# Two-layer modulated token mixer (attention, convolution, Fourier, pooling) with gated FFN

A Trainium2 kernel in Tile, and a series of changes to it. Each change is traced through the code, then its result is given.

For each of two layers, mix_phase normalises and modulates x into hi and lo operand tiles, runs attention, convolution, Fourier and pooling branches into M, and projects M back onto x; ffn then applies a gated feed-forward block, in layer 0 with a seven-product block scheme over Operands tiles. Most matmuls take three products of rounded and remainder parts on the tensor engine into PSUM tags pt, pf and pb, while the vector and scalar engines evacuate and normalise and, with GPSIMD, split weights. Weights stream through wp in the order of queue, activations use alp's 28 slots, and x and other fixed buffers have their own tags in up. Python generators interleave the convolution taps, modulation matmuls and projections with attention. Dependencies between tile accesses order the engines, and tiles sharing a tag take its slots in code order.

## The inputs

The reference program's inputs, by name, type and shape:

~~~text
x: float32 [1, 512, 1024]
c: float32 [1, 1024]
ctx: float32 [1, 256, 1024]
c_ctx: float32 [1024]
w_mod: float32 [2, 1024, 6144]
b_mod: float32 [2, 6144]
g_norm1: float32 [2, 1024]
g_norm2: float32 [2, 1024]
w_in: float32 [2, 1024, 1536]
q_norm_g: float32 [2, 64]
k_norm_g: float32 [2, 64]
w_fourier: float32 [2, 256, 256]
conv_dw_w: float32 [2, 31, 256]
conv_dw_b: float32 [2, 256]
conv_ln_g: float32 [2, 256]
conv_ln_b: float32 [2, 256]
w_conv_pw: float32 [2, 256, 256]
w_pool: float32 [2, 4, 64, 64]
pool_scale: float32 [2, 256]
w_out: float32 [2, 1024, 1024]
w_ffn_in: float32 [2, 1024, 5632]
w_ffn_out: float32 [2, 2816, 1024]
~~~

## The kernel

This version passes the check below. Parts that the changes do not touch are left out, as marked.

~~~python
import math
from collections import namedtuple
from contextlib import ExitStack
import numpy as np
import concourse.bass as bass
import concourse.tile as tile
from concourse import mybir
from concourse._compat import with_exitstack
from concourse.masks import make_identity
F32 = mybir.dt.float32
F32R = mybir.dt.float32r
AF = mybir.ActivationFunctionType
ALU = mybir.AluOpType
AX = mybir.AxisListType
PSUM = bass.MemoryType.PSUM
P = 128
NL, NC = 512, 256
T = NL + NC
D = 1024
KD = D // P
DEPTH = 2
HD = 64
NQ, NKV = 4, 2
CONVW = 31
PADC = CONVW // 2
DFF = 2816
NF = DFF // P
WINDOWS = (2, 4, 8, 16)
EPS = 1e-6
OFF_K, OFF_F, OFF_C, OFF_P, D_IN = 256, 512, 768, 1280, 1536
LAT, CTX = slice(0, NL), slice(NL, T)
V_G1, V_G2, V_BM, V_DB, V_LG, V_LB, V_PS, V_TAP, V_QG, V_KG, NV = \
    0, 8, 16, 64, 66, 68, 70, 72, 134, 198, 262
Pace = namedtuple("Pace", "cols taps0 step0 taps side fill share side_n")
FAST = (True, False)
PACE = (Pace(12, 6, 3, 2, 4, 3.0, 0.7, 10), Pace(8, 10, 2, 2, 2, 3.0, 0.3, 8))
@with_exitstack
def kernel_body(ctx: ExitStack, tc: tile.TileContext, xT, ctxT, vec, cst, dft,
                                w_mod, w_in, w_fourier, w_conv_pw, w_pool, w_out, w_ffn_in,
                                w_ffn_out, outT):
    nc = tc.nc
    dve, act, pool, pe = nc.vector, nc.scalar, nc.gpsimd, nc.tensor
    cp = ctx.enter_context(tc.tile_pool(name="cp", bufs=1))
    up = ctx.enter_context(tc.tile_pool(name="up", bufs=1))
    alp = ctx.enter_context(tc.tile_pool(name="alp", bufs=28))
    wp = ctx.enter_context(tc.tile_pool(name="wp", bufs=11))
    tp = ctx.enter_context(tc.tile_pool(name="tp", bufs=4))
    dp = ctx.enter_context(tc.tile_pool(name="dp", bufs=1, space=bass.MemoryType.DRAM))
    pp = ctx.enter_context(tc.tile_pool(name="pp", bufs=2, space=PSUM))
    sp = ctx.enter_context(tc.tile_pool(name="sp", bufs=2))
    tags = {f"x{k}": (768, 1) for k in range(KD)}
    tags.update(g0=(816, 1), g1=(816, 1), c0=(784, 1), c1=(784, 1), a1=(784, 1),
                b0=(792, 1), b1=(792, 1), pr=(784, 3), t=(792, 4))
    def U(name, tag, dt=F32):
        w, n = tags[tag]
        return up.tile([P, w], dt, tag=tag, name=name, bufs=n)
    def AL(name, dt=F32R):
        return alp.tile([P, T], dt, tag="al", name=name)
    def W(name, dt=F32R):
        return wp.tile([P, 1024], dt, tag="w", name=name)
    def AT(name, dt=F32):
        return tp.tile([P, T], dt, tag="at", name=name)
    def RAW(name):
        return W(name, F32)
    flip = [0]
    def PT(name):
        return pp.tile([P, 512], F32, tag="pt", name=name)
    def PF(name):
        return pp.tile([P, 512], F32, tag="pf", name=name)
    def PA(name):
        flip[0] ^= 1
        return (PT, PF)[flip[0]](name)
    def PB(name):
        return pp.tile([P, 1024], F32, tag="pb", name=name)
    def S(name):
        return sp.tile([P, 256 if name == "me" else 32], F32, tag=name, name=name, bufs={"st": 4}.get(name))
    def b32(ap):
        return ap.bitcast(F32)
    def sub_lo(eng, out, full, hi):
        eng.tensor_tensor(out=out, in0=full, in1=b32(hi), op=ALU.subtract)
    vt = cp.tile([P, DEPTH * NV + 16], F32, name="vt")
    act.dma_start(out=vt, in_=vec)
    cs = cp.tile([P, cst.shape[1]], F32, name="cs")
    ident = cp.tile([P, P], F32, name="ident")
    make_identity(nc, ident)
    sel = cp.tile([P, 2], F32, name="sel")
# ... lines 87 to 89 left out
    ones = cp.tile([P, P], F32, name="ones")
    pool.memset(ones, 1.0)
    epst = cp.tile([P, 1], F32, name="epst")
    pool.memset(epst, EPS)
    ropec = cs[:, 0:256].rearrange("p (a d) -> p a d", a=4)
    ropes = cs[:, 256:512].rearrange("p (a d) -> p a d", a=4)
# ... lines 96 to 98 left out
    invw = cs[:, 800:802]
    def vcol(l, off, n=1):
        return vt[:, l * NV + off:l * NV + off + n]
    act.dma_start(out=cs, in_=cst)
    x = [None] * KD
    xsp = dp.tile([KD, P, NL], F32, name="xsp")
    def load_x(k, lat, ctx_=None):
        x[k] = U(f"x{k}", f"x{k}")
        nc.sync.dma_start(out=x[k][:, LAT], in_=lat[k])
        if ctx_ is not None:
            nc.sync.dma_start(out=x[k][:, CTX], in_=ctx_[k])
    scp = cp.tile([P, KD, 32], F32, name="scp")
    pool.memset(scp, 0.0)
    act.activation(out=scp[:, :, 0:2],
                   in_=vt[:, DEPTH * NV:].rearrange("p (s k) -> p k s", s=2), func=AF.Silu)
    modT = [cp.tile([P, 48, 2], F32, name=f"mod{l}") for l in range(DEPTH)]
    aT = [cp.tile([P, 2, KD, 2], F32, name=f"a{l}") for l in range(DEPTH)]
    rtab = [None] * 4
    gsw = [cp.tile([P, 4, HD], F32, name="gs")] * DEPTH
    def behind(i, j):
        tc.add_manual_dep(i.ins, j.ins.name, mybir.DependencyInfo(
            mybir.DependencyClass.NoSync, mybir.DependencyReason.DATA), reason="order")
    gate = [None]
    last_pe = [None]
    def mm(*a, **kw):
        i = last_pe[0] = pe.matmul(*a, **kw)
        if gate[0] is not None:
            behind(i, gate[0])
            gate[0] = None
    def tr(*a):
        i = last_pe[0] = pe.transpose(*a)
        if gate[0] is not None:
            behind(i, gate[0])
            gate[0] = None
    def chain(*gs):
        for g in gs:
            yield from g
    queue, ready = [], {}
    lo_eng, sum_eng, tsum_eng = [dve], [dve], [dve]
    def split(raw, n, name):
        hi, lo = W(name + "h"), W(name + "l")
        act.copy(out=hi[:, :n], in_=raw[:, :n])
        sub_lo(lo_eng[0], lo[:, :n], raw[:, :n], hi[:, :n])
        return hi, lo
    def load(src, name, n=1024):
        raw = RAW(name)
        nc.sync.dma_start(out=raw[:, :n].rearrange("p (a b) -> p a b", b=src.shape[2]), in_=src)
        return split(raw, n, name)
    def rows(ap):
        return ap.rearrange("(k p) c -> p k c", p=P)
    def load_conv(wi, b, h):
        raw = RAW("wc")
        v = raw.rearrange("p (k j c) -> p k j c", k=4, j=2)
        for j in range(2):
            o = OFF_C + 256 * j + 128 * b
            nc.sync.dma_start(out=v[:, :, j, :], in_=rows(wi[512 * h:512 * h + 512, o:o + 128]))
        return split(raw, 1024, "wc")
    def load_small(l):
        raw = RAW("sm")
        nc.sync.dma_start(out=raw[:, 0:512].rearrange("p (a b) -> p a b", a=2), in_=rows(w_conv_pw[l]))
        pool.memset(raw[:, 512:768], 0.0)
        for g in range(4):
            b, h = g // 2, g % 2
            nc.sync.dma_start(out=raw[64 * h:64 * h + 64, 512 + 128 * b + 64 * h:512 + 128 * b + 64 * h + 64],
                              in_=w_pool[l, g])
        return split(raw, 768, "sm")
    def load_fold(l):
        raw = W("wf", F32)
        nc.sync.dma_start(out=raw[:, 0:512].rearrange("p (a b) -> p a b", a=2), in_=rows(w_fourier[l]))
        hi, lo = W("fwh"), W("fwl")
        for i, bd in enumerate((cosbd, sinbd)):
            ps = PF("fold")
            for b in range(2):
                mm(ps[:, 256 * b:256 * b + 256], bd, raw[:, 256 * b:256 * b + 256], start=True, stop=True)
            act.copy(out=hi[:, 512 * i:512 * i + 512], in_=ps)
            sub_lo(dve, lo[:, 512 * i:512 * i + 512], ps, hi[:, 512 * i:512 * i + 512])
        return hi, lo
    def load_dft(l):
        raw = RAW("dft")
        nc.sync.dma_start(out=raw, in_=dft)
        return split(raw, 1024, "dft")
    def load_ff(l, c):
        raws = []
        for o, i in ((0, 0), (0, 1), (DFF, 1), (DFF, 0)):
            raw = AT("ff")[:, 0:512]
            nc.sync.dma_start(out=raw.rearrange("p (a b) -> p a b", b=P), in_=rows(w_ffn_in[l][512 * i:512 * i + 512, o + P * c:o + P * c + P]))
            raws.append(raw)
        a1, a2, g2, g1 = raws
        ops = {}
        def cut(nm, full):
            w = ops[nm] = W("f" + nm)
            hi, lo = w[:, 0:512], w[:, 512:1024]
            act.copy(out=hi, in_=full)
            sub_lo(lo_eng[0], lo, full, hi)
        def comb(out, in0, in1, op):
            sum_eng[0].tensor_tensor(out=out, in0=in0, in1=in1, op=op)
        cut("a11", a1)
        cut("a12", a2)
        cut("a22", g2)
        comb(g2, g1, g2, ALU.add)
        comb(g1, a1, g1, ALU.subtract)
        comb(a1, g2, a1, ALU.subtract)
        comb(a2, a2, a1, ALU.subtract)
        for nm, full in (("s2", a1), ("s3", g1), ("s1", g2), ("s4", a2)):
            cut(nm, full)
        return ops
    for l in range(DEPTH):
        wi = w_in[l]
        for kp in range(4):
            queue.append((("qkv", l, kp), lambda wi=wi, kp=kp: load(rows(wi[256 * kp:256 * kp + 256, 0:OFF_F]), "wq")))
        for b in range(2):
            for h in range(2):
# ... lines 211 to 218 left out
        for m in range(KD):
            queue.append((("o", l, m), lambda l=l, m=m: load(rows(w_out[l][:, 128 * m:128 * m + 128]), "wo")))
        def ff(c, l=l):
            queue.append((("ff", l, c), lambda: load_ff(l, c)))
        def fa(c, l=l):
            queue.append((("fa", l, c), lambda: load(rows(w_ffn_in[l][:, 128 * c:128 * c + 128]), "fa")))
            queue.append((("fg", l, c), lambda: load(rows(w_ffn_in[l][:, DFF + 128 * c:DFF + 128 * c + 128]), "fg")))
        def fo(c, l=l):
            queue.append((("fo", l, c), lambda: load(rows(w_ffn_out[l][128 * c:128 * c + 128, :]), "fo")))
# ... lines 228 to 243 left out
    def fetch(key, more=0):
        if not order:
            order.update({k: i for i, (k, _) in enumerate(queue)})
        while issued[0] < min(order[key] + 1 + more, len(queue)):
            k, f = queue[issued[0]]
            issued[0] += 1
            ready[k] = f()
    def need(key):
        fetch(key, ahead[0])
        return ready.pop(key)
    def mm3(out, wh, wl, xh, xl, first, last):
        mm(out, wh, xh, start=first, stop=False)
        mm(out, wh, xl, start=False, stop=False)
        mm(out, wl, xh, start=False, stop=last)
    def scaled_gain(l, i, k0, k1):
        sc = modT[l][:, 8 + 24 * i + k0:8 + 24 * i + k1, :]
        g = vcol(l, (V_G1, V_G2)[i] + k0, k1 - k0).unsqueeze(2).to_broadcast([P, k1 - k0, 2])
        dve.scalar_tensor_tensor(out=aT[l][:, i, k0:k1, :], in0=sc, scalar=1.0, in1=g, op0=ALU.add, op1=ALU.mult)
    def mod_pairs(l, q0, q1, mix=True):
        def fetch_w(q):
            raws = []
            for k in range(0, KD if q < q1 else 0, 4 if mix else 3):
                raw = W("wm", F32) if mix else U("wm", "pr")
                n = min(KD - k, 4 if mix else 3)
                nc.sync.dma_start(out=raw[:, 0:256 * n].rearrange("p (k c) -> p k c", k=n),
                                  in_=rows(w_mod[l, P * k:P * k + P * n, 256 * q:256 * q + 256]))
                raws += [raw[:, 256 * i:256 * i + 256] for i in range(n)]
            return raws
        def finish(q, me):
            ps = PF("mods")
            for c in range(2):
                tr(ps[:, 128 * c:128 * c + 128], me[:, 128 * c:128 * c + 128], ident)
            m2 = modT[l][:, 2 * q:2 * q + 2, :]
            dve.tensor_reduce(out=m2, in_=ps[:, 0:256].rearrange("p (c g w) -> p c w g", c=2, g=4)[:, :, 0:2, :], axis=AX.X, op=ALU.add)
            dve.tensor_tensor(out=m2, in0=m2, in1=vcol(l, V_BM + 2 * q, 2).unsqueeze(2).to_broadcast([P, 2, 2]), op=ALU.add)
            if q // 4 in (1, 4):
                scaled_gain(l, q // 12, 2 * q % 8, 2 * q % 8 + 2)
        raws = fetch_w(q0)
        yield 0
        prev = None
        for q in range(q0, q1):
            ps = PF("mod")
            for k in range(KD):
                g = k % 4
                mm(ps[32 * g:32 * g + 32, 0:256], scp[:, k, :], raws[k],
                   start=k < 4, stop=k >= 4, tile_position=(0, 32 * g))
            raws = fetch_w(q + 1)
            if prev is not None:
                finish(*prev)
            me = S("me")
            act.copy(out=me[:, 0:256], in_=ps[:, 0:256])
            prev = q, me
            yield 1.0
        finish(*prev)
    def quarter_load(l, q):
        out = []
        for k in range(KD):
            if q % 2 == 0:
                if k % 2 == 0:
                    raw = W("wm", F32)
                v = raw[:, 512 * (k % 2):512 * (k % 2) + 512]
            else:
                v = AL("wm", F32)[:, 0:512] if k in (4, 5) else U("wm", ("g0", "g1", "c0", "c1", "", "", "b0", "b1")[k])[:, 0:512]
# ... lines 307 to 309 left out
        return out
    def quarter(l, q, raws):
        mes = []
        for j in range(2):
# ... lines 314 to 330 left out
    class Norm:
        def __init__(self, nm, direct=KD - 2):
            self.direct = direct
            if direct:
                self.acc = [U("acc" + nm, "b0") if nm == "b" else AL("acc" + nm, F32), U("acd" + nm, "a1")]
            self.seen = set()
            self.R = {}
            self.ps = {}
            self.late = []
            self.applied = set()
# ... lines 341 to 363 left out
        def rstd(self, sl):
            n = sl.stop - sl.start
            if self.direct:
                ps = PF("ssq")
                terms = [a[:, sl] for a in self.acc] + [t[:, 0:n] for z, t in self.late if z == sl]
                self.late = [z for z in self.late if z[0] != sl]
                for i, t in enumerate(terms):
                    mm(ps[:, 0:n], ones, t, start=i == 0, stop=i == len(terms) - 1)
            else:
                ps = self.ps[sl.start]
            R = U("R", "pr")
            act.activation(out=R[:, 0:n], in_=ps[:, 0:n], func=AF.Sqrt, scale=1.0 / D, bias=epst)
            dve.reciprocal(out=R[:, 0:n], in_=R[:, 0:n])
            self.R[sl.start] = R
        def apply(self, l, i, k, sl, s, A):
            if (k, sl.start) in self.applied:
                return
            self.applied.add((k, sl.start))
            n = sl.stop - sl.start
            R = self.R[sl.start]
            t = U("xt", "t")
            hi = A.h(k, sl)
            shift = modT[l][:, 24 * i + k, s:s + 1]
            dve.scalar_tensor_tensor(out=t[:, 0:n], in0=x[k][:, sl], scalar=aT[l][:, i, k, s:s + 1],
                                     in1=R[:, 0:n], op0=ALU.mult, op1=ALU.mult)
            act.activation(out=hi, in_=t[:, 0:n], func=AF.Identity, bias=shift)
            dve.scalar_tensor_tensor(out=A.l(k, sl), in0=t[:, 0:n], scalar=shift, in1=b32(hi),
                                     op0=ALU.add, op1=ALU.subtract)
        def full(self, l, i, k, pieces, dst):
            o, R = pieces[0][0].start, self.R[pieces[0][0].start]
            n = pieces[-1][0].stop - o
# ... lines 395 to 402 left out
    class Acts:
        def __init__(self, nm, ctx_=True):
            self.lt = [[AL(f"{nm}{i}{k}") for k in range(KD)] for i in "hl"]
        def at(self, i, k, sl):
            return self.lt[i][k][:, sl]
        def h(self, k, sl):
            return self.at(0, k, sl)
        def l(self, k, sl):
            return self.at(1, k, sl)
    class Operands:
        def __init__(self, n):
            self.n = n
            self.t, self.f1, self.f2 = {}, {}, {}
        def tile_(self, nm, k):
            if (nm, k) not in self.t:
                self.t[nm, k] = AL(f"{nm}{k}")
            return self.t[nm, k]
        def h(self, nm, k):
            return self.tile_(nm, k)[:, 0:self.n]
        def l(self, nm, k):
            return self.tile_(nm, k)[:, self.n:2 * self.n]
        def cut(self, nm, k, full, eng=None):
            act.copy(out=self.h(nm, k), in_=full)
            sub_lo(eng or dve, self.l(nm, k), full, self.h(nm, k))
        def first(self, norm, l, k, half):
            k, low = k % 4, k >= 4
            if not low:
                self.f2[k] = U("bf", "b1") if k == 0 else U("bf", "pr") if k == 1 else AL("bf", F32)
            full = self.f2[k][:, self.n * low:self.n * (low + 1)]
            norm.full(l, 1, k + 4 * low, half, full)
            self.cut("b21" if low else "b11", k, full)
        def second(self, norm, l, half):
            n = self.n
            for k in range(4):
                f = self.f1[k] = AL("bf", F32)
                norm.full(l, 1, k, half, f[:, 0:n])
                self.cut("b12", k, f[:, 0:n])
            for k in range(4):
                b12, b22 = self.f1[k][:, 0:n], self.f1[k][:, n:2 * n]
                b11, b21 = self.f2[k][:, 0:n], self.f2[k][:, n:2 * n]
                norm.full(l, 1, 4 + k, half, b22)
                self.cut("b22", k, b22)
                for out, in0, in1 in ((b11, b12, b11), (b12, b22, b12), (b22, b22, b11), (b21, b21, b22)):
                    tsum_eng[0].tensor_tensor(out=out, in0=in0, in1=in1, op=ALU.subtract)
        def third(self):
            n = self.n
            for nm, o in (("t2", n), ("t3", 0)):
                for k in range(4):
                    self.cut(nm, k, self.f1[k][:, o:o + n])
            for k in (2, 3, 0, 1):
                for nm, o in (("t1", 0), ("t4", n)):
                    self.cut(nm, k, self.f2[k][:, o:o + n])
# ... lines 455 to 479 left out
    def rope(t, na, nh, a0, i):
# ... lines 481 to 491 left out
        dve.tensor_tensor(out=t[:, 0:w], in0=t[:, 0:w], in1=t2[:, 0:w], op=ALU.add)
    def ctx_gain(t, c0, n, i, l):
        v = t[:, c0:c0 + n * HD].rearrange("p (g d) -> p g d", d=HD)
        dve.tensor_tensor(out=v, in0=v, in1=gsw[l][:, 2 * i:2 * i + 1, :].to_broadcast([P, n, HD]), op=ALU.mult)
    def mix_phase(l, norm, A, filler):
        pace = PACE[l]
        last = l == DEPTH - 1
        NCH = 4 if last else 6
        streams = [LAT] if last else [LAT, CTX]
        lo_eng[0] = pool
        A = A or Acts("xn")
# ... lines 503 to 527 left out
        def qpos(i):
            return (i // 2, (i % 2) * 256) if i < 4 else (i - 4, 512)
# ... lines 530 to 539 left out
        def tap(b, j):
            return vcol(l, V_TAP + CONVW * b + j)
# ... lines 542 to 572 left out
        def pull(n):
            for _ in range(n):
                next(taps, None)
# ... lines 576 to 622 left out
                def cols(out, j, sl):
                    for k in range(KD):
                        if k == 4:
                            yield 0.005 * (sl.stop - sl.start)
                        c = slice((k % 4) * 256 + 128 * j, (k % 4) * 256 + 128 * j + 128)
                        mm3(out, ws[k // 4][0][:, c], ws[k // 4][1][:, c], A.h(k, sl), A.l(k, sl), k == 0, k == KD - 1)
# ... lines 629 to 651 left out
        def u_at(i):
            j, o = (i // 2, 256 * (i % 2)) if i < 4 else (i - 4, 512)
            return usb[j][:, o:o + 256]
        ubs = [U(f"ub{b}", f"b{b}") for b in range(2)]
        M = Acts("mx", ctx_=not last)
# ... lines 657 to 721 left out
        def hl(t, nm):
            h, lo = AL(nm + "h"), AL(nm + "l")
            act.copy(out=h[:, 0:512], in_=t[:, 0:512])
            sub_lo(dve, lo[:, 0:512], t[:, 0:512], h[:, 0:512])
            return h, lo
        def fourier_prep():
# ... lines 728 to 736 left out
            if not last:
                C = W("fc", F32)[:, 0:512]
# ... lines 739 to 743 left out
        def fourier():
# ... lines 745 to 748 left out
            def mmf(out, h, lo, c, t, first, fin):
                cc, tt = slice(c, c + 128), slice(256 * t, 256 * t + 256)
                mm(out, h[:, cc], th[:, tt], start=first, stop=False)
                mm(out, h[:, cc], tl[:, tt], start=False, stop=False)
                mm(out, lo[:, cc], th[:, tt], start=False, stop=fin)
            G = []
# ... lines 755 to 790 left out
            G = []
# ... lines 792 to 802 left out
            for o in range(2):
                ps = PF("fo")
                for b in range(2):
                    for i in range(2):
                        c = slice(512 * i + 256 * b + 128 * o, 512 * i + 256 * b + 128 * o + 128)
                        g = slice(256 * i, 256 * i + 256)
                        mm3(ps[:, 0:256], fh[:, c], fl[:, c], G[b][0][:, g], G[b][1][:, g], b + i == 0, b + i == 2)
                pv = ps[:, 0:256].rearrange("p (k n) -> p k n", k=2)
                ov = lambda a: a.rearrange("p (n k) -> p k n", k=2)
                act.activation(out=ov(M.h(2 + o, CTX)), in_=pv, func=AF.Copy, scale=math.sqrt(2.0))
                dve.scalar_tensor_tensor(out=ov(M.l(2 + o, CTX)), in0=pv, scalar=math.sqrt(2.0),
                                         in1=ov(b32(M.h(2 + o, CTX))), op0=ALU.mult, op1=ALU.subtract)
                yield 1.3
        at = [U("at1", "x5") if j else AL("at0", F32) for j in range(2)]
        qTs = {}
        def make_qT(i):
            j, o = qpos(i)
            st = AT("qst", F32R)
            src = qsb[j][:, o:o + 256].rearrange("p (h d) -> p h d", h=4)
            sv = lambda a: a[:, 0:512].rearrange("p (h s d) -> p h s d", h=4, s=2)
            act.copy(out=sv(st)[:, :, 0, :], in_=src)
            dve.tensor_tensor(out=sv(st)[:, :, 1, :], in0=src, in1=sv(b32(st[:, 0:512]))[:, :, 0, :], op=ALU.subtract)
            ps = PT("qT")
            for h in range(NQ):
                tr(ps[:, P * h:P * h + P], b32(st[:, P * h:P * h + P]), ident)
            qTs[i] = AT("qT", F32R)
            act.copy(out=qTs[i][:, 0:512], in_=ps[:, 0:512])
        class Tile:
            def __init__(self, q, h):
                self.q, self.h, self.kv = q, h, h // 2
                self.nk = 2 if q >= 4 else 6
                self.k0 = 6 - self.nk
            def soft(self):
                if self.q not in qTs:
                    make_qT(self.q)
                ps = PB("S")
                lhs = qTs[self.q][:, P * self.h:P * self.h + P]
                kw, k0 = P * self.nk, P * self.k0
                for c0 in range(0, kw, 512):
                    c1 = min(kw, c0 + 512)
                    mm(ps[:, c0:c1], lhs, K1[self.kv][:, k0 + c0:k0 + c1], start=True, stop=False)
                    mm(ps[:, c0:c1], lhs, K2[self.kv][:, k0 + c0:k0 + c1], start=False, stop=True)
                st = S("st")
                dve.tensor_reduce(out=st[:, 0:1], in_=ps[:, 0:kw], axis=AX.X, op=ALU.max, negate=True)
                pr = self.pr = U("pr", "pr")
                act.activation(out=pr[:, 0:kw], in_=ps[:, 0:kw], func=AF.Exp, bias=st[:, 0:1], accum_out=st[:, 1:2])
                dve.reciprocal(out=st[:, 2:3], in_=st[:, 1:2])
                act.activation(out=pr[:, 0:kw], in_=pr[:, 0:kw], func=AF.Copy, scale=st[:, 2:3])
            def flip(self, pair):
                self.pt = AT("pt")
                for j, (c0, n) in enumerate(((0, 2),) if self.nk == 2 else ((0, 4), (4, 2))):
                    pt = PT("PT")
                    for c in range(n):
                        tr(pt[:, P * c:P * c + P], self.pr[:, P * (c0 + c):P * (c0 + c) + P], ident)
                    dst = self.pt[:, P * c0:P * (c0 + n)]
                    if j:
                        dve.tensor_copy(out=dst, in_=pt[:, 0:P * n])
                    else:
                        act.copy(out=dst, in_=pt[:, 0:P * n])
                if self.h % 2 == 0:
                    return
                po = PT("pv")
                for c in range(self.nk):
                    v = vsb[:, P * (self.k0 + c) + 64 * self.kv:P * (self.k0 + c) + 64 * self.kv + 64]
                    for g in range(2):
                        mm(po[64 * g:64 * g + 64, 0:P], v, pair[g].pt[:, P * c:P * c + P], start=c == 0, stop=c == self.nk - 1,
                           tile_position=(0, 64 * g))
                act.copy(out=at[self.kv][:, P * self.q:P * self.q + P], in_=po[:, 0:P])
        def mix_at():
            for kv in range(2):
                for sl in streams:
                    act.copy(out=M.h(kv, sl), in_=at[kv][:, sl])
                    sub_lo(dve, M.l(kv, sl), at[kv][:, sl], M.h(kv, sl))
        def conv_out():
            zt = [U(f"zt{j}", f"g{j}") for j in range(2)]
# ... lines 878 to 934 left out
        ending = [False]
        tiles = [Tile(q, h) for q in range(NCH) for h in range(NQ)]
        other = chain(cols, pool_cols(), token_major("u", range(NCH), lambda i, ps: act.copy(out=u_at(i), in_=ps[:, 0:256]), PF),
                      fourier_prep(), pool_mix(), tail())
        owed = [0.0]
        def fill(n):
            owed[0] += n
            gate[0] = last_pe[0]
            while owed[0] > 0:
                c = next(other, None)
                if c is None:
                    owed[0] = 0
                    break
                owed[0] -= c
            gate[0] = None
        pull(pace.taps0)
        for i in range(len(tiles) + 2):
            if i < len(tiles):
                tiles[i].soft()
            next(filler, None)
            fill(pace.fill * pace.share)
            if i >= 2:
                tiles[i - 2].flip(tiles[i - 3:i - 1])
            fill(pace.fill * (1 - pace.share))
            if i >= pace.step0:
                pull(pace.taps)
                for _ in range(pace.side):
                    next(side, None)
        pull(99)
        gate[0] = None
        mix_at()
        for _ in other:
            pass
        ahead[0] = 0
        n2 = Norm("b")
        HA, HB = slice(0, 256), slice(256, 512)
        order = (6, 7, 2, 3, 0, 1, 4, 5)
        def part(m, w, sl, ps, ks=order):
            for k in ks:
                mm3(ps, w[0][:, P * k:P * k + P], w[1][:, P * k:P * k + P], M.h(k, sl), M.l(k, sl), k == order[0], k == order[-1])
        def adds(m, half, ps):
            for sl, s in half:
                dve.scalar_tensor_tensor(out=x[m][:, sl], in0=ps[:, sl.start - half[0][0].start:sl.stop - half[0][0].start],
                                         scalar=modT[l][:, 16 + m, s:s + 1], in1=x[m][:, sl], op0=ALU.mult, op1=ALU.add)
            n2.square(m, whole(half))
        def whole(half):
            return slice(half[0][0].start, half[-1][0].stop)
        def proj(m, w, half, ps):
            ps = ps[:, 0:whole(half).stop - whole(half).start]
            part(m, w, whole(half), ps)
            adds(m, half, ps)
# ... lines 986 to 1020 left out
        A = Operands(whole(first).stop) if FAST[l] else Acts("xf", not last)
# ... lines 1022 to 1032 left out
    def ffn(l, norm, first, second, A, filler):
# ... lines 1034 to 1037 left out
        def glu(c, pa_, pg, sl):
            hh, hlo = h[c]
            n = sl.stop - sl.start
            t = U("ht", "t")
            act.activation(out=t[:, 0:n], in_=pa_, func=AF.Silu)
            dve.tensor_tensor(out=t[:, 0:n], in0=t[:, 0:n], in1=pg, op=ALU.mult)
            act.copy(out=hh[:, sl], in_=t[:, 0:n])
            sub_lo(dve, hlo[:, sl], t[:, 0:n], hh[:, sl])
        def newh(c):
            if FAST[l] and c == NF - 1:
                h[c] = (AL("hh"), AL("hl"))
                return
            tg = ("g", "c", "b")[c % 3]
            h[c] = (U("hh", tg + "0", F32R), U("hl", tg + "1", F32R))
        def fast_first():
            ws = [need(("fa", l, 0)), need(("fg", l, 0)), need(("fa", l, 1)), need(("fg", l, 1))]
            n = A.n
            for c in range(2):
                newh(c)
            for z in range(2):
                if z == 0:
                    pbs = [PB("ag") for _ in range(2)]
                    out = [pbs[i // 2][:, 512 * (i % 2):512 * (i % 2) + n] for i in range(4)]
                else:
                    out = [PA("ag")[:, 0:n] for i in range(4)]
                    A.second(norm, l, second)
                for pair in ((0, 1), (2, 3)) if z else ((0, 1, 2, 3),):
                    for k in range(KD):
                        nm = f"b{1 + k // 4}{1 + z}"
                        for i in pair:
                            mm3(out[i], ws[i][0][:, P * k:P * k + P], ws[i][1][:, P * k:P * k + P], A.h(nm, k % 4), A.l(nm, k % 4),
                                k == 0, k == KD - 1)
                for c in range(2):
                    glu(c, out[2 * c], out[2 * c + 1], slice(n * z, n * z + n))
            A.third()
        def fast(c, ops):
            n = A.n
            banks = []
            def product(w, b):
                if not banks:
                    pb = PB("ag")
                    banks.extend((pb[:, 0:n], pb[:, 512:512 + n]))
                out = banks.pop(0)
                for k in range(4):
                    mm3(out, ops[w][:, P * k:P * k + P], ops[w][:, 512 + P * k:512 + P * k + P], A.h(b, k), A.l(b, k), k == 0, k == 3)
                return out
            def add(out, ps, other):
                dve.tensor_tensor(out=out, in0=ps, in1=other, op=ALU.add)
            s_, g_, cu, y_ = (U(nm, "t") for nm in ("hs", "hg", "hc", "hy"))
            hh, hlo = h[c]
            lo_, hi_ = slice(0, n), slice(n, 2 * n)
            def close(w):
                act.activation(out=s_[:, w], in_=s_[:, w], func=AF.Silu)
                dve.tensor_tensor(out=s_[:, w], in0=s_[:, w], in1=g_[:, w], op=ALU.mult)
                act.copy(out=hh[:, w], in_=s_[:, w])
                sub_lo(dve, hlo[:, w], s_[:, w], hh[:, w])
            act.copy(out=cu[:, lo_], in_=product("a11", "b11"))
            add(s_[:, lo_], product("a12", "b21"), cu[:, lo_])
            add(cu[:, hi_], product("s2", "t2"), cu[:, lo_])
            add(y_[:, lo_], product("s3", "t3"), cu[:, hi_])
            p5 = product("s1", "t1")
            add(g_[:, hi_], p5, y_[:, lo_])
            add(y_[:, hi_], p5, cu[:, hi_])
            add(g_[:, lo_], product("a22", "t4"), y_[:, lo_])
            close(lo_)
            banks[:] = [PA("agl")[:, 0:n]]
            add(s_[:, hi_], product("s4", "b22"), y_[:, hi_])
            close(hi_)
        def fast_steps():
            nxt = None
            fast_first()
            for s in range(1, ns):
                fin = s == ns - 1
                newh(2 * s)
                fast(2 * s, need(("ff", l, 2 * s)))
                if fin:
                    newh(2 * s + 1)
                    fast(2 * s + 1, need(("ff", l, 2 * s + 1)))
                wo = [need(("fo", l, 2 * s - 2)), need(("fo", l, 2 * s - 1))]
                if fin:
                    wl = [need(("fo", l, NF - 2)), need(("fo", l, NF - 1))]
                    for sl, st in streams:
                        out_step(s - 1, sl, st, wo, False)
                        out_step(s, sl, st, wl, True)
                        if not last:
                            n1.rstd(sl)
                            if st == 0:
                                for _ in filler:
                                    pass
                                nxt = Acts("xn")
                                for k in range(2):
                                    n1.apply(l + 1, 0, k, sl, st, nxt)
                else:
                    for sl, st in streams:
                        out_step(s - 1, sl, st, wo, False)
                    newh(2 * s + 1)
                    fast(2 * s + 1, need(("ff", l, 2 * s + 1)))
                next(filler, None)
            return nxt
        def first_step():
            ws = [need(("fa", l, 0)), need(("fg", l, 0)), need(("fa", l, 1)), need(("fg", l, 1))]
            for c in range(2):
                newh(c)
            for sl, s in first + second:
                n = sl.stop - sl.start
                wide = n == 512
                if wide or last and sl is first[0][0]:
                    pbs = [PB("ag") for _ in range(2)]
                    out = [pbs[i // 2][:, 512 * (i % 2):512 * (i % 2) + n] for i in range(4)]
                elif last:
                    out = [PA("ag")[:, 0:n] for i in range(4)]
                else:
                    pbs = [PA("ag") for _ in range(2)]
                    out = [pbs[i // 2][:, 256 * (i % 2):256 * (i % 2) + n] for i in range(4)]
                for k in range(KD):
                    norm.apply(l, 1, k, sl, s, A)
                if wide or last:
                    for k in range(KD):
                        for i in range(4):
                            mm3(out[i], ws[i][0][:, P * k:P * k + P], ws[i][1][:, P * k:P * k + P],
                                A.h(k, sl), A.l(k, sl), k == 0, k == KD - 1)
                else:
                    for i in range(4):
                        for k in range(KD):
                            mm3(out[i], ws[i][0][:, P * k:P * k + P], ws[i][1][:, P * k:P * k + P],
                                A.h(k, sl), A.l(k, sl), k == 0, k == KD - 1)
                for c in range(2):
                    glu(c, out[2 * c], out[2 * c + 1], sl)
        def ag(c, sl, ws):
            n = sl.stop - sl.start
            if n == 512:
                ps = PB("ag")
            else:
                ps = PA("agc")
            for i in range(2):
                for k in range(KD):
                    mm3(ps[:, n * i:n * i + n], ws[i][0][:, P * k:P * k + P], ws[i][1][:, P * k:P * k + P],
                        A.h(k, sl), A.l(k, sl), k == 0, k == KD - 1)
            glu(c, ps[:, 0:n], ps[:, n:2 * n], sl)
        def out_step(s, sl, st, ws, fin):
            n = sl.stop - sl.start
            for m in range(KD):
                ps = PA("fo")
                for j, c in enumerate((2 * s, 2 * s + 1)):
                    hh, hlo = h[c]
                    mm3(ps[:, :n], ws[j][0][:, P * m:P * m + P], ws[j][1][:, P * m:P * m + P], hh[:, sl], hlo[:, sl], j == 0, j == 1)
                dve.scalar_tensor_tensor(out=x[m][:, sl], in0=ps[:, :n], scalar=modT[l][:, 40 + m, st:st + 1], in1=x[m][:, sl],
                                         op0=ALU.mult, op1=ALU.add)
                if fin and not last:
                    n1.square(m, sl)
                    if st == 0:
                        nc.sync.dma_start(out=xsp[m], in_=x[m][:, sl])
                if fin and last:
                    nc.sync.dma_start(out=outT[m], in_=x[m][:, sl])
        streams = [(LAT, 0)] if last else [(LAT, 0), (CTX, 1)]
        ns = NF // 2
        nxt = None
        if FAST[l]:
            nxt = fast_steps()
        else:
            first_step()
        for s in range(1, 1 if FAST[l] else ns):
            fin = s == ns - 1
            wa = [need(("fa", l, 2 * s)), need(("fg", l, 2 * s))]
            newh(2 * s)
            for sl, st in streams:
                ag(2 * s, sl, wa)
            wo = [need(("fo", l, 2 * s - 2)), need(("fo", l, 2 * s - 1))]
            if not fin:
                for sl, st in streams:
                    out_step(s - 1, sl, st, wo, False)
            wb = [need(("fa", l, 2 * s + 1)), need(("fg", l, 2 * s + 1))]
            newh(2 * s + 1)
            if fin:
# ... lines 1212 to 1215 left out
                out_step(s, LAT, 0, wo, True)
                if not last:
                    n1.rstd(LAT)
                    ag(2 * s + 1, CTX, wb)
                    out_step(s, CTX, 1, wo, True)
                    n1.rstd(CTX)
            else:
                for sl, st in streams:
                    ag(2 * s + 1, sl, wb)
            next(filler, None)
        for _ in filler:
            pass
        return n1, nxt
    lo_eng[0] = pool
    norm = Norm("s", 0)
    for k in range(KD):
        load_x(k, xT)
    quarters = [quarter_load(0, 0)]
    fetch(("qkv", 0, 0))
    for k in range(KD):
        nc.sync.dma_start(out=x[k][:, CTX], in_=ctxT[k])
    quarters.append(quarter_load(0, 1))
    fetch(("qkv", 0, 1))
    quarter(0, 0, quarters.pop(0))
    ahead[0] = 0
    for k in range(KD):
        norm.square(k, LAT)
    norm.rstd(LAT)
    A = Acts("xn")
    norm.apply(0, 0, 0, LAT, 0, A)
    for k in range(KD):
        norm.square(k, CTX)
    norm.rstd(CTX)
    for l in range(DEPTH):
        nxt = mix_phase(l, norm, A, mod_pairs(l, 8, 24))
        filler = mod_pairs(1, 0, 8, False) if l == 0 else iter(())
        norm, A = ffn(l, *nxt, filler)
def _constants():
    f32 = np.float32
    t = np.arange(NL)
    nf = HD // 4
    inv = (f32(10000.0) ** (-np.arange(nf, dtype=f32) / f32(nf))).astype(f32)
    row = (t // 64).astype(f32)
    col = (t % 64).astype(f32)
    ang = np.concatenate([row[:, None] * inv, col[:, None] * inv], axis=-1)
    cos = np.repeat(np.cos(ang), 2, axis=1).astype(f32)
    sin = np.repeat(np.sin(ang), 2, axis=1).astype(f32) * np.tile(np.array([-1, 1], f32), HD // 2)
    tok = lambda a: a.reshape(4, P, HD).transpose(1, 0, 2).reshape(P, 256)
    j = np.arange(HD)
    w = 2 * np.pi * np.outer(j, j) / HD
    bd = np.zeros((P, 2, P))
    for i in range(2):
        sl = slice(64 * i, 64 * i + 64)
        bd[sl, 0, sl] = np.cos(w)
        bd[sl, 1, sl] = -np.sin(w)
    edge = np.ones((P, 2, 2, 8), f32)
    invw = np.zeros((P, 2), f32)
    n = 256
    tt = np.arange(n)
    for g, win in enumerate(WINDOWS):
        cnt = np.clip(tt - win // 2 + win, 0, n) - np.clip(tt - win // 2, 0, n)
        pr = slice(64 * (g % 2), 64 * (g % 2) + 64)
        edge[pr, g // 2, 0] = win / cnt[:8]
        edge[pr, g // 2, 1] = win / cnt[-8:]
        invw[pr, g // 2] = 1.0 / win
    cst = np.concatenate([tok(cos), tok(sin), bd.reshape(P, 256), edge.reshape(P, 32), invw], axis=1).astype(f32)
    p, k1 = np.arange(P)[:, None], np.arange(P)[None, :]
    blocks = []
    for k2 in (0, 2, 1):
        a = 2 * np.pi * ((4 * k1 + k2) * p % NL) / NL
        blocks += [np.cos(a), np.sin(a)]
    blocks += [-blocks[5], blocks[4]]
    dft = np.concatenate(blocks, axis=1) / math.sqrt(NL * HD)
    return np.ascontiguousarray(cst), np.ascontiguousarray(dft.astype(f32))
# ... lines 1290 to 1300 left out
_WEIGHTS = ['w_mod', 'w_in', 'w_fourier', 'w_conv_pw', 'w_pool', 'w_out', 'w_ffn_in', 'w_ffn_out']
def kernel(**inputs):
# ... lines 1303 to 1315 left out
    for name, a in ins.items():
        arrays[f"in_{name}_dram"] = a
        args.append(nc.dram_tensor(f"in_{name}_dram", a.shape, mybir.dt.from_np(a.dtype), kind="ExternalInput").ap())
    args.append(nc.dram_tensor("out_0_dram", (KD, P, NL), F32, kind="ExternalOutput").ap())
# ... lines 1320 to 1325 left out
~~~

## The check

Each version is built for the chip and then run in the instruction-level simulator with its race detector on. The run must end, and the outputs must be finite and agree with the reference within bounds. A version can fail by a data race (a PSUM bank conflict among them), a semaphore race, a deadlock, NaN or inf, wrong values, a read of memory that it has not written, or a refusal by the build. The simulator fills memory that was never written with NaN and refuses most reads of bytes that still belong to an earlier tile. Tile gives a tile its slot at its first write; tiles of one tag take their slots in the order in which the code first writes them, while other ready work may be reordered; a deadlock over slots is found when the kernel is built.

## Change 1, to the kernel above

This one passes the check and is taken as given; a later change starts from it.

~~~diff
--- before.py
+++ after.py
@@ -1104,7 +1104,6 @@
             add(s_[:, hi_], product("s4", "b22"), y_[:, hi_])
             close(hi_)
         def fast_steps():
-            nxt = None
             fast_first()
             for s in range(1, ns):
                 fin = s == ns - 1
@@ -1121,12 +1120,6 @@
                         out_step(s, sl, st, wl, True)
                         if not last:
                             n1.rstd(sl)
-                            if st == 0:
-                                for _ in filler:
-                                    pass
-                                nxt = Acts("xn")
-                                for k in range(2):
-                                    n1.apply(l + 1, 0, k, sl, st, nxt)
                 else:
                     for sl, st in streams:
                         out_step(s - 1, sl, st, wo, False)
~~~

## Change 2, to the kernel above

~~~diff
--- before.py
+++ after.py
@@ -1225,7 +1225,7 @@
             next(filler, None)
         for _ in filler:
             pass
-        return n1, nxt
+        return n1
     lo_eng[0] = pool
     norm = Norm("s", 0)
     for k in range(KD):
@@ -1249,7 +1249,7 @@
     for l in range(DEPTH):
         nxt = mix_phase(l, norm, A, mod_pairs(l, 8, 24))
         filler = mod_pairs(1, 0, 8, False) if l == 0 else iter(())
-        norm, A = ffn(l, *nxt, filler)
+        norm, A = ffn(l, *nxt, filler), None
 def _constants():
     f32 = np.float32
     t = np.arange(NL)
~~~

The change makes ffn return only n1 and passes None as A into the next mix_phase, while fast_steps still builds and partly fills its nxt. Two things are to be checked: whether alp's 28 slots serve both the Acts of fast_steps and that of mix_phase, and whether every LAT slice mix_phase reads from its Acts is written there, given the entries in n1.applied.

`Acts` names sixteen `AL` tiles, but a slot is granted at a first write. In `fast_steps` only `n1.apply(l + 1, 0, k, sl, st, nxt)` with k = 0 and 1 writes, so xnh0, xnh1, xnl0 and xnl1 take four slots. Their accessors all lie inside `apply`, so they can be released. Sixteen more make twenty of `bufs=28`; slots do not decide.

Those two calls run over `LAT` and leave (0, 0) and (1, 0) in `n1.applied`. The same `n1` enters layer 1 as `norm`, while `A` is None and a second `Acts("xn")` is made. An `apply` for k = 0 or 1 over `LAT` now meets `if (k, sl.start) in self.applied:` and returns before writing.

For `CTX` the key is (0, 512), which is not recorded, so xnh0 gets its slot with columns 512:768, while 0:512 still belong to an earlier `al` tile, such as one of layer 0's `Operands`. Projections such as `cols` start at k = 0, and the first matmul over `LAT` takes `A.h(0, sl)`. It reads xnh0's unwritten columns. A chip would multiply stale operands.

Verdict: it reads memory that it has not written, or goes out of bounds.

Result: the version read memory that it had not written, or went out of bounds.

~~~text
RuntimeError: Attempt to read data for sbuf tensor xnh0_8379 (id: 984) accessed memory that's potentially conflicting with
  - b211_3254 (line 58, id: 460)
~~~

## Change 3, on top of change 1

This one passes the check and is taken as given; some later changes start from it.

~~~diff
--- before.py
+++ after.py
@@ -179,11 +179,11 @@
         return split(raw, 1024, "dft")
     def load_ff(l, c):
         raws = []
-        for o, i in ((0, 0), (0, 1), (DFF, 1), (DFF, 0)):
-            raw = AT("ff")[:, 0:512]
-            nc.sync.dma_start(out=raw.rearrange("p (a b) -> p a b", b=P), in_=rows(w_ffn_in[l][512 * i:512 * i + 512, o + P * c:o + P * c + P]))
+        for o in (0, DFF):
+            raw = RAW("ff")
+            nc.sync.dma_start(out=raw.rearrange("p (a b) -> p a b", b=P), in_=rows(w_ffn_in[l][:, o + P * c:o + P * c + P]))
             raws.append(raw)
-        a1, a2, g2, g1 = raws
+        a1, a2, g1, g2 = (r[:, 512 * i:512 * i + 512] for r in raws for i in range(2))
         ops = {}
         def cut(nm, full):
             w = ops[nm] = W("f" + nm)
@@ -817,7 +817,7 @@
         qTs = {}
         def make_qT(i):
             j, o = qpos(i)
-            st = AT("qst", F32R)
+            st = AL("qst")
             src = qsb[j][:, o:o + 256].rearrange("p (h d) -> p h d", h=4)
             sv = lambda a: a[:, 0:512].rearrange("p (h s d) -> p h s d", h=4, s=2)
             act.copy(out=sv(st)[:, :, 0, :], in_=src)
@@ -1126,7 +1126,6 @@
                     newh(2 * s + 1)
                     fast(2 * s + 1, need(("ff", l, 2 * s + 1)))
                 next(filler, None)
-            return nxt
         def first_step():
             ws = [need(("fa", l, 0)), need(("fg", l, 0)), need(("fa", l, 1)), need(("fg", l, 1))]
             for c in range(2):
@@ -1184,9 +1183,8 @@
                     nc.sync.dma_start(out=outT[m], in_=x[m][:, sl])
         streams = [(LAT, 0)] if last else [(LAT, 0), (CTX, 1)]
         ns = NF // 2
-        nxt = None
         if FAST[l]:
-            nxt = fast_steps()
+            fast_steps()
         else:
             first_step()
         for s in range(1, 1 if FAST[l] else ns):
@@ -1218,7 +1216,7 @@
             next(filler, None)
         for _ in filler:
             pass
-        return n1, nxt
+        return n1
     lo_eng[0] = pool
     norm = Norm("s", 0)
     for k in range(KD):
@@ -1242,7 +1240,7 @@
     for l in range(DEPTH):
         nxt = mix_phase(l, norm, A, mod_pairs(l, 8, 24))
         filler = mod_pairs(1, 0, 8, False) if l == 0 else iter(())
-        norm, A = ffn(l, *nxt, filler)
+        norm, A = ffn(l, *nxt, filler), None
 def _constants():
     f32 = np.float32
     t = np.arange(NL)
~~~

## Change 4, on top of change 3

~~~diff
--- before.py
+++ after.py
@@ -43,8 +43,7 @@
     cp = ctx.enter_context(tc.tile_pool(name="cp", bufs=1))
     up = ctx.enter_context(tc.tile_pool(name="up", bufs=1))
     alp = ctx.enter_context(tc.tile_pool(name="alp", bufs=28))
-    wp = ctx.enter_context(tc.tile_pool(name="wp", bufs=11))
-    tp = ctx.enter_context(tc.tile_pool(name="tp", bufs=4))
+    wp = ctx.enter_context(tc.tile_pool(name="wp", bufs=14))
     dp = ctx.enter_context(tc.tile_pool(name="dp", bufs=1, space=bass.MemoryType.DRAM))
     pp = ctx.enter_context(tc.tile_pool(name="pp", bufs=2, space=PSUM))
     sp = ctx.enter_context(tc.tile_pool(name="sp", bufs=2))
@@ -58,8 +57,6 @@
         return alp.tile([P, T], dt, tag="al", name=name)
     def W(name, dt=F32R):
         return wp.tile([P, 1024], dt, tag="w", name=name)
-    def AT(name, dt=F32):
-        return tp.tile([P, T], dt, tag="at", name=name)
     def RAW(name):
         return W(name, F32)
     flip = [0]
@@ -825,7 +822,7 @@
             ps = PT("qT")
             for h in range(NQ):
                 tr(ps[:, P * h:P * h + P], b32(st[:, P * h:P * h + P]), ident)
-            qTs[i] = AT("qT", F32R)
+            qTs[i] = AL("qT")
             act.copy(out=qTs[i][:, 0:512], in_=ps[:, 0:512])
         class Tile:
             def __init__(self, q, h):
@@ -848,24 +845,25 @@
                 act.activation(out=pr[:, 0:kw], in_=ps[:, 0:kw], func=AF.Exp, bias=st[:, 0:1], accum_out=st[:, 1:2])
                 dve.reciprocal(out=st[:, 2:3], in_=st[:, 1:2])
                 act.activation(out=pr[:, 0:kw], in_=pr[:, 0:kw], func=AF.Copy, scale=st[:, 2:3])
-            def flip(self, pair):
-                self.pt = AT("pt")
+            def flip(self, pt_):
+                e = self.h % 2
                 for j, (c0, n) in enumerate(((0, 2),) if self.nk == 2 else ((0, 4), (4, 2))):
                     pt = PT("PT")
                     for c in range(n):
                         tr(pt[:, P * c:P * c + P], self.pr[:, P * (c0 + c):P * (c0 + c) + P], ident)
-                    dst = self.pt[:, P * c0:P * (c0 + n)]
+                    dst = pt_[j][:, 512 * e:512 * e + P * n]
                     if j:
                         dve.tensor_copy(out=dst, in_=pt[:, 0:P * n])
                     else:
                         act.copy(out=dst, in_=pt[:, 0:P * n])
-                if self.h % 2 == 0:
+                if not e:
                     return
                 po = PT("pv")
                 for c in range(self.nk):
                     v = vsb[:, P * (self.k0 + c) + 64 * self.kv:P * (self.k0 + c) + 64 * self.kv + 64]
                     for g in range(2):
-                        mm(po[64 * g:64 * g + 64, 0:P], v, pair[g].pt[:, P * c:P * c + P], start=c == 0, stop=c == self.nk - 1,
+                        o = 512 * g + P * (c % 4)
+                        mm(po[64 * g:64 * g + 64, 0:P], v, pt_[c // 4][:, o:o + P], start=c == 0, stop=c == self.nk - 1,
                            tile_position=(0, 64 * g))
                 act.copy(out=at[self.kv][:, P * self.q:P * self.q + P], in_=po[:, 0:P])
         def mix_at():
@@ -948,13 +946,17 @@
                 owed[0] -= c
             gate[0] = None
         pull(pace.taps0)
+        pt_ = None
         for i in range(len(tiles) + 2):
             if i < len(tiles):
                 tiles[i].soft()
             next(filler, None)
             fill(pace.fill * pace.share)
             if i >= 2:
-                tiles[i - 2].flip(tiles[i - 3:i - 1])
+                t = tiles[i - 2]
+                if t.h % 2 == 0:
+                    pt_ = [W("pt", F32) for _ in range(1 if t.nk == 2 else 2)]
+                t.flip(pt_)
             fill(pace.fill * (1 - pace.share))
             if i >= pace.step0:
                 pull(pace.taps)
@@ -1061,12 +1063,14 @@
                 else:
                     out = [PA("ag")[:, 0:n] for i in range(4)]
                     A.second(norm, l, second)
-                for pair in ((0, 1), (2, 3)) if z else ((0, 1, 2, 3),):
-                    for k in range(KD):
-                        nm = f"b{1 + k // 4}{1 + z}"
-                        for i in pair:
-                            mm3(out[i], ws[i][0][:, P * k:P * k + P], ws[i][1][:, P * k:P * k + P], A.h(nm, k % 4), A.l(nm, k % 4),
-                                k == 0, k == KD - 1)
+                for k in range(KD):
+                    if z:
+                        nm = ("b12", "b22")[k // 4]
+                    else:
+                        nm = ("b11", "b21")[k // 4]
+                    xh, xl = A.h(nm, k % 4), A.l(nm, k % 4)
+                    for i in range(4):
+                        mm3(out[i], ws[i][0][:, P * k:P * k + P], ws[i][1][:, P * k:P * k + P], xh, xl, k == 0, k == KD - 1)
                 for c in range(2):
                     glu(c, out[2 * c], out[2 * c + 1], slice(n * z, n * z + n))
             A.third()
~~~

The change removes tp, widens wp to 14 buffers, moves qT to al, packs the pt tiles of two heads into shared W tiles, and merges fast_first's matmul loops. Two things are to be checked: whether qst and qT in alp and pt_ in wp get slots in code order without a cyclic wait, and whether flip's reads of pt_ address the columns its copies wrote.

`make_qT` runs at a chunk's first head. Its qst is finished after four `tr` calls, and qT after the four heads' `soft`, before the next chunk's. With A's sixteen, at0 and the two `usb` tiles that makes twenty-one of 28 `al` slots. `pt_` is made at an even head and last read by the odd head's `mm` calls, before the next pair, so two `w` slots at most join the weights that eleven served, and three were added. Four `at` tiles of 768 fp32 were 12288 bytes, as are three `w` tiles of 1024, so the partition load is unchanged.

A copy writes block c of head parity e to `pt_[j]` at column 512 * e + P * (c - c0), with j = 0, c0 = 0 for c < 4 and j = 1, c0 = 4 above. The read takes `pt_[c // 4]` at 512 * g + P * (c % 4): the same place with g = e. With `nk` 2, only `pt_[0]` is used.

With z = 1 the merged loop opens four groups at once. They lie in four one-bank tiles, two `pt` and two `pf`; the Trainium skill's page on PSUM limits what a group's start clears to its own bank.

Verdict: it passes the check.

Result: the version passed the check.

## Change 5, to the kernel above

~~~diff
--- before.py
+++ after.py
@@ -179,11 +179,11 @@
         return split(raw, 1024, "dft")
     def load_ff(l, c):
         raws = []
-        for o, i in ((0, 0), (0, 1), (DFF, 1), (DFF, 0)):
-            raw = AT("ff")[:, 0:512]
-            nc.sync.dma_start(out=raw.rearrange("p (a b) -> p a b", b=P), in_=rows(w_ffn_in[l][512 * i:512 * i + 512, o + P * c:o + P * c + P]))
+        for o in (0, DFF):
+            raw = RAW("ff")
+            nc.sync.dma_start(out=raw.rearrange("p (a b) -> p a b", b=P), in_=rows(w_ffn_in[l][:, o + P * c:o + P * c + P]))
             raws.append(raw)
-        a1, a2, g2, g1 = raws
+        a1, a2, g1, g2 = (r[:, 512 * i:512 * i + 512] for r in raws for i in range(2))
         ops = {}
         def cut(nm, full):
             w = ops[nm] = W("f" + nm)
@@ -817,7 +817,7 @@
         qTs = {}
         def make_qT(i):
             j, o = qpos(i)
-            st = AT("qst", F32R)
+            st = AL("qst")
             src = qsb[j][:, o:o + 256].rearrange("p (h d) -> p h d", h=4)
             sv = lambda a: a[:, 0:512].rearrange("p (h s d) -> p h s d", h=4, s=2)
             act.copy(out=sv(st)[:, :, 0, :], in_=src)
~~~

The change loads load_ff's weights as two full-height RAW tiles sliced into a1, a2, g1 and g2, and takes qst from al instead of at. Two things are to be checked: whether qst can take its turn among alp's 28 slots while A, M and at0 hold theirs, and whether wp's 11 slots suffice for load_ff's two raws, seven cuts and the weights still held.

`make_qT` writes qst by one `act.copy` and one subtract, and its last readers are the four `tr` calls that follow, so nothing later in code has to run before its slot returns. Inside the attention loop A holds sixteen `al` slots, at0 one and the `usb` tiles two; qst is the twentieth of 28. M's sixteen do not come on top of A's: `chain` runs `cols`, `pool_cols()` and `token_major("u"` to their end before `pool_mix()` and `tail()`, and `mix_at()` writes M's k = 0 and 1 after the loop.

`load_ff` takes two raws and seven cuts, nine of wp's eleven slots. `fast_first` holds eight for its four weights, nine while the last is split, and reads them all without needing the first ff. After that `fast` reads its seven cuts without needing `wo`, and `out_step` reads `wo` without needing the next ff; `wo` with `wl` peaks at nine. The filler runs with `mix` False, so its raws use `pr`.

In each raw, columns 0:512 are weight rows 0..511 and 512:1024 the others, so `a1, a2, g1, g2` name the same blocks as the four former loads.

Verdict: it passes the check.

Result: the version passed the check.

## Change 6, on top of change 3

~~~diff
--- before.py
+++ after.py
@@ -111,6 +111,9 @@
     pool.memset(scp, 0.0)
     act.activation(out=scp[:, :, 0:2],
                    in_=vt[:, DEPTH * NV:].rearrange("p (s k) -> p k s", s=2), func=AF.Silu)
+    gains = cp.tile([P, DEPTH, 2 * KD], F32, name="gains")
+    for l in range(DEPTH):
+        pool.tensor_scalar(out=gains[:, l, :], in0=vcol(l, V_G1, 2 * KD), scalar1=math.sqrt(D), scalar2=None, op0=ALU.mult)
     modT = [cp.tile([P, 48, 2], F32, name=f"mod{l}") for l in range(DEPTH)]
     aT = [cp.tile([P, 2, KD, 2], F32, name=f"a{l}") for l in range(DEPTH)]
     rtab = [None] * 4
@@ -257,7 +260,7 @@
         mm(out, wl, xh, start=False, stop=last)
     def scaled_gain(l, i, k0, k1):
         sc = modT[l][:, 8 + 24 * i + k0:8 + 24 * i + k1, :]
-        g = vcol(l, (V_G1, V_G2)[i] + k0, k1 - k0).unsqueeze(2).to_broadcast([P, k1 - k0, 2])
+        g = gains[:, l, 8 * i + k0:8 * i + k1].unsqueeze(2).to_broadcast([P, k1 - k0, 2])
         dve.scalar_tensor_tensor(out=aT[l][:, i, k0:k1, :], in0=sc, scalar=1.0, in1=g, op0=ALU.add, op1=ALU.mult)
     def mod_pairs(l, q0, q1, mix=True):
         def fetch_w(q):
@@ -817,7 +820,7 @@
         qTs = {}
         def make_qT(i):
             j, o = qpos(i)
-            st = AL("qst")
+            st = AT("qst", F32R)
             src = qsb[j][:, o:o + 256].rearrange("p (h d) -> p h d", h=4)
             sv = lambda a: a[:, 0:512].rearrange("p (h s d) -> p h s d", h=4, s=2)
             act.copy(out=sv(st)[:, :, 0, :], in_=src)
~~~

The change adds a gains table holding the norm gains times math.sqrt(D), has scaled_gain read it instead of vt, and moves qst back to tp. Two things are to be checked: whether aT built from gains and the R that rstd forms multiply to the reference's normalised scale, and whether qst, qT and pt can share tp's four slots.

`rstd` applies `AF.Sqrt` with `scale=1.0 / D` and `bias=epst` to the sum of squares and then `dve.reciprocal`, so R is already one over the root mean square. `gains` holds columns 0..15 of a layer's vectors, both norm gains, times `math.sqrt(D)` = 32, and `8 * i + k0` picks the right ones. `scaled_gain` therefore makes every `aT` entry it writes 32 times (1 + scale) times the gain.

`apply` multiplies x by `aT` and by R, so the value before the shift is 32 times too large. Nothing in `apply` takes the factor out. It enters both norms, i = 0 for the mixers and i = 1 for the FFN. In `glu` one projection passes through `AF.Silu` and multiplies the other, so the product of the two can grow by about 32 * 32 = 1024 before `out_step` adds it to x, and x goes to `outT`.

The four `at` slots hold. `make_qT` needs qst and qT when every pair flipped so far is complete; later, qT and the pair's two pt tiles make three. The run ends normally and the output values are wrong.

Verdict: it gives wrong values.

Result: the version gave wrong values.

~~~text
output 0 (1, 512, 1024): relative error 9.775e+02 (under 2e-2 is asked for); farthest at (0, 320, 372): -733409.0 for -658.3438720703125
~~~

## Change 7, to the kernel above

This one passes the check and is taken as given; later changes start from it.

~~~diff
--- before.py
+++ after.py
@@ -33,7 +33,7 @@
     0, 8, 16, 64, 66, 68, 70, 72, 134, 198, 262
 Pace = namedtuple("Pace", "cols taps0 step0 taps side fill share side_n")
 FAST = (True, False)
-PACE = (Pace(12, 6, 3, 2, 4, 3.0, 0.7, 10), Pace(8, 10, 2, 2, 2, 3.0, 0.3, 8))
+PACE = (Pace(12, 6, 3, 3, 4, 3.0, 0.7, 10), Pace(8, 10, 2, 3, 2, 3.0, 0.3, 8))
 @with_exitstack
 def kernel_body(ctx: ExitStack, tc: tile.TileContext, xT, ctxT, vec, cst, dft,
                                 w_mod, w_in, w_fourier, w_conv_pw, w_pool, w_out, w_ffn_in,
@@ -273,11 +273,13 @@
             ps = PF("mods")
             for c in range(2):
                 tr(ps[:, 128 * c:128 * c + 128], me[:, 128 * c:128 * c + 128], ident)
-            m2 = modT[l][:, 2 * q:2 * q + 2, :]
-            dve.tensor_reduce(out=m2, in_=ps[:, 0:256].rearrange("p (c g w) -> p c w g", c=2, g=4)[:, :, 0:2, :], axis=AX.X, op=ALU.add)
-            dve.tensor_tensor(out=m2, in0=m2, in1=vcol(l, V_BM + 2 * q, 2).unsqueeze(2).to_broadcast([P, 2, 2]), op=ALU.add)
-            if q // 4 in (1, 4):
-                scaled_gain(l, q // 12, 2 * q % 8, 2 * q % 8 + 2)
+            dve.tensor_reduce(out=modT[l][:, 2 * q:2 * q + 2, :], in_=ps[:, 0:256].rearrange("p (c g w) -> p c w g", c=2, g=4)[:, :, 0:2, :],
+                              axis=AX.X, op=ALU.add)
+            if q % 4 == 3:
+                v = modT[l][:, 2 * q - 6:2 * q + 2, :]
+                dve.tensor_tensor(out=v, in0=v, in1=vcol(l, V_BM + 2 * q - 6, KD).unsqueeze(2).to_broadcast([P, KD, 2]), op=ALU.add)
+                if q // 4 in (1, 4):
+                    scaled_gain(l, q // 12, 0, KD)
         raws = fetch_w(q0)
         yield 0
         prev = None
~~~

## Change 8, on top of change 7

~~~diff
--- before.py
+++ after.py
@@ -1193,9 +1193,8 @@
                     nc.sync.dma_start(out=outT[m], in_=x[m][:, sl])
         streams = [(LAT, 0)] if last else [(LAT, 0), (CTX, 1)]
         ns = NF // 2
-        nxt = None
         if FAST[l]:
-            nxt = fast_steps()
+            fast_steps()
         else:
             first_step()
         for s in range(1, 1 if FAST[l] else ns):
@@ -1227,7 +1226,7 @@
             next(filler, None)
         for _ in filler:
             pass
-        return n1, nxt
+        return n1
     lo_eng[0] = pool
     norm = Norm("s", 0)
     for k in range(KD):
@@ -1251,7 +1250,7 @@
     for l in range(DEPTH):
         nxt = mix_phase(l, norm, A, mod_pairs(l, 8, 24))
         filler = mod_pairs(1, 0, 8, False) if l == 0 else iter(())
-        norm, A = ffn(l, *nxt, filler)
+        norm, A = ffn(l, *nxt, filler), None
 def _constants():
     f32 = np.float32
     t = np.arange(NL)
~~~

The change discards the value of fast_steps, makes ffn return only n1, and hands None as A to the next mix_phase. Two things are to be checked: whether the Acts that mix_phase then creates has every (k, LAT) slice written before matmuls read it, given what n1.applied records, and whether alp's 28 slots serve its tiles beside those fast_steps wrote.

`fast_steps` still builds its own `Acts("xn")` and calls `n1.apply(l + 1, 0, k, sl, st, nxt)` for k = 0 and 1 when `st == 0`, that is over `LAT`. Each call adds its key, (0, 0) or (1, 0), to `n1.applied` and writes only that first set, which no one receives now. `norm` in layer 1 is the same `n1`, while `A` is None, so `A = A or Acts("xn")` names sixteen new tiles.

For them an `apply` with k = 0 or 1 over `LAT` stops at `if (k, sl.start) in self.applied:`. Over `CTX` the key is (0, 512), not recorded, so columns 512:768 are written and the new xnh0 gets a slot. Its columns 0:512 still belong to an earlier `al` tile, such as an `Operands` tile of layer 0. Projections such as `cols` begin with k = 0, and `mm3` takes `A.h(0, LAT)` first: a read of bytes this tile never wrote.

Slots are not the trouble. Only four tiles of the first set are ever written, and 4 + 16 is below 28. On a chip the matmuls would use stale layer-0 data, so the fault is real there too.

Verdict: it reads memory that it has not written, or goes out of bounds.

Result: the version read memory that it had not written, or went out of bounds.

~~~text
RuntimeError: Attempt to read data for sbuf tensor xnh0_8355 (id: 984) accessed memory that's potentially conflicting with
  - b212_3274 (line 58, id: 463)
~~~
